# Post-norm tail of each layer: mean square folded in two halves, first half of the gain product done earlier, and the final row block updated and stored in two column halves

A Trainium2 kernel in raw Bass, reviewed for correctness before it was run.

## The reference

~~~python
import math
import jax
import jax.numpy as jnp
from jax import lax
import numpy as np
D_MODEL = 1024
BATCH = 1
SEQ = 512
DEPTH = 2
A_HEADS = 4
A_NOPE = 64
A_ROPE = 32
A_V = 64
Q_LORA = 192
KV_LORA = 128
ROPE_THETA = 10000.0
B_HEADS = 4
B_DIM = 64
DILATED_PATTERNS = ((128, 1), (512, 4), (2048, 16))
DIL_BLOCK = 128
C_HEADS = 4
C_DIM = 64
IDX_HEADS = 8
IDX_DIM = 32
IDX_TOPK_MAX = 256
D_HEADS = 4
D_QK = 32
D_V = 64
BRANCH_WIDTH = 256
MIX_WIDTH = 4 * BRANCH_WIDTH
NUM_BUCKETS = 32
MAX_DISTANCE = 2048
BIAS_HEADS = B_HEADS + C_HEADS + D_HEADS
Q_BLOCK = 128
NEG_INF = -1e30
EPS = 1e-6
SPLIT_SIZES = (
    Q_LORA, KV_LORA, A_ROPE, BRANCH_WIDTH,
    BRANCH_WIDTH, BRANCH_WIDTH, BRANCH_WIDTH, BRANCH_WIDTH,
    BRANCH_WIDTH, BRANCH_WIDTH, BRANCH_WIDTH, IDX_HEADS * IDX_DIM, IDX_DIM, IDX_HEADS, BRANCH_WIDTH,
    2 * D_HEADS * D_QK, 2 * D_HEADS * D_QK, D_HEADS * D_V, BRANCH_WIDTH,
)
IN_COLS = sum(SPLIT_SIZES)
kernel_name = "hybrid_mla_dilated_dsa_diff_parallel_heads"
def rms_norm(x, g):
    xf = x.astype(jnp.float32)
    y = xf * lax.rsqrt(jnp.mean(xf * xf, axis=-1, keepdims=True) + EPS)
    return (y * g.astype(jnp.float32)).astype(x.dtype)
def t5_bucket(rel):
    n = jnp.maximum(rel, 0)
    max_exact = NUM_BUCKETS // 2
    nf = jnp.maximum(n, max_exact).astype(jnp.float32)
    large = max_exact + (jnp.log(nf / max_exact) / math.log(MAX_DISTANCE / max_exact)
                         * (NUM_BUCKETS - max_exact)).astype(jnp.int32)
    large = jnp.minimum(large, NUM_BUCKETS - 1)
    return jnp.where(n < max_exact, n, large)
def rope_tables(seq):
    inv = ROPE_THETA ** (-jnp.arange(0, A_ROPE, 2, dtype=jnp.float32) / A_ROPE)
    ang = jnp.arange(seq, dtype=jnp.float32)[:, None] * inv[None, :]
    return jnp.cos(ang), jnp.sin(ang)
def apply_rope(x, cos, sin):
    half = x.shape[-1] // 2
    x1, x2 = x[..., :half], x[..., half:]
    return jnp.concatenate([x1 * cos - x2 * sin, x1 * sin + x2 * cos], axis=-1).astype(x.dtype)
def to_blocks(a, nb):
    return jnp.moveaxis(a.reshape((a.shape[0], nb, Q_BLOCK) + a.shape[2:]), 1, 0)
def from_blocks(a):
    a = jnp.moveaxis(a, 0, 1)
    return a.reshape((a.shape[0], a.shape[1] * a.shape[2]) + a.shape[3:])
def mla_branch(c_q, c_kv, k_rope, q_norm, kv_norm, w_uq, w_ukv, cos, sin):
    bsz, seq, _ = c_q.shape
    q = (rms_norm(c_q, q_norm) @ w_uq).reshape(bsz, seq, A_HEADS, A_NOPE + A_ROPE)
    q_nope = q[..., :A_NOPE]
    q_rope = apply_rope(q[..., A_NOPE:], cos[:, None, :], sin[:, None, :])
    kv = (rms_norm(c_kv, kv_norm) @ w_ukv).reshape(bsz, seq, A_HEADS, A_NOPE + A_V)
    k_nope, v = kv[..., :A_NOPE], kv[..., A_NOPE:]
    k_rope = apply_rope(k_rope, cos, sin)
    scale = (A_NOPE + A_ROPE) ** -0.5
    keys = jnp.arange(seq)
    def block(args):
        qn, qr, t0 = args
        t = t0 + jnp.arange(Q_BLOCK)
        s = (jnp.einsum('bqhd,bshd->bhqs', qn, k_nope)
             + jnp.einsum('bqhd,bsd->bhqs', qr, k_rope)).astype(jnp.float32) * scale
        s = jnp.where(keys[None, :] <= t[:, None], s, NEG_INF)
        p = jax.nn.softmax(s, axis=-1).astype(v.dtype)
        return jnp.einsum('bhqs,bshd->bqhd', p, v)
    nb = seq // Q_BLOCK
    o = lax.map(block, (to_blocks(q_nope, nb), to_blocks(q_rope, nb), jnp.arange(nb) * Q_BLOCK))
    return from_blocks(o).reshape(bsz, seq, A_HEADS * A_V)
def dilated_pattern(q, k, v, table, window, dilation):
    bsz, seq, heads, dim = q.shape
    n = seq // dilation
    span = window // dilation
    blk = min(DIL_BLOCK, n)
    nb = -(-n // blk)
    n_pad = nb * blk
    def to_classes(a):
        a = jnp.swapaxes(a.reshape(bsz, n, dilation, heads, dim), 1, 2)
        a = jnp.pad(a, ((0, 0), (0, 0), (0, n_pad - n), (0, 0), (0, 0)))
        return a.reshape(bsz, dilation, nb, blk, heads, dim)
    def with_prev(a):
        prev = jnp.pad(a, ((0, 0), (0, 0), (1, 0), (0, 0), (0, 0), (0, 0)))[:, :, :-1]
        return jnp.concatenate([prev, a], axis=3)
    qc = to_classes(q)
    kc = with_prev(to_classes(k))
    vc = with_prev(to_classes(v))
    rel = jnp.arange(blk)[:, None] + blk - jnp.arange(2 * blk)[None, :]
    bias = jnp.transpose(table[t5_bucket(rel * dilation)], (0, 2, 1))
    in_band = ((rel >= 0) & (rel <= span))[None, :, None, :]
    has_prev = (jnp.arange(nb)[:, None, None, None] > 0) | (jnp.arange(2 * blk)[None, None, None, :] >= blk)
    mask = in_band & has_prev
    s = jnp.einsum('brnqhd,brnkhd->brnqhk', qc, kc).astype(jnp.float32) * (dim ** -0.5)
    s = jnp.where(mask, s + bias, NEG_INF)
    m = jnp.max(s, axis=-1)
    p = jnp.exp(s - m[..., None])
    l = jnp.sum(p, axis=-1)
    o = jnp.einsum('brnqhk,brnkhd->brnqhd', p, vc.astype(jnp.float32)) / l[..., None]
    def from_classes(a):
        a = a.reshape((bsz, dilation, n_pad) + a.shape[4:])[:, :, :n]
        return jnp.swapaxes(a, 1, 2).reshape((bsz, seq) + a.shape[3:])
    return from_classes(o), from_classes(m), from_classes(l)
def dilated_branch(q, k, v, table):
    bsz, seq, _ = q.shape
    q, k, v = (a.reshape(bsz, seq, B_HEADS, B_DIM) for a in (q, k, v))
    outs = [dilated_pattern(q, k, v, table, w, d) for (w, d) in DILATED_PATTERNS]
    o = jnp.stack([r[0] for r in outs])
    m = jnp.stack([r[1] for r in outs])
    l = jnp.stack([r[2] for r in outs])
    wts = l * jnp.exp(m - jnp.max(m, axis=0, keepdims=True))
    y = jnp.sum(wts[..., None] * o, axis=0) / jnp.sum(wts, axis=0)[..., None]
    return y.reshape(bsz, seq, BRANCH_WIDTH).astype(q.dtype)
def sparse_branch(q, k, v, q_idx, k_idx, w_idx, table, k_top):
    bsz, seq, _ = q.shape
    q = q.reshape(bsz, seq, C_HEADS, C_DIM)
    k = k.reshape(bsz, seq, C_HEADS, C_DIM)
    v = v.reshape(bsz, seq, C_HEADS, C_DIM)
    q_idx = q_idx.reshape(bsz, seq, IDX_HEADS, IDX_DIM)
    keys = jnp.arange(seq)
    gather = jax.vmap(lambda kb, ib: kb[ib])
    def block(args):
        qb, qib, wb, t0 = args
        t = t0 + jnp.arange(Q_BLOCK)
        logit = jnp.einsum('bqhd,bsd->bqhs', qib, k_idx).astype(jnp.float32) * (IDX_DIM ** -0.5)
        score = jnp.einsum('bqhs,bqh->bqs', jax.nn.relu(logit), wb.astype(jnp.float32)) * (IDX_HEADS ** -0.5)
        score = jnp.where(keys[None, None, :] <= t[None, :, None], score, NEG_INF)
        _, idx = lax.top_k(score, k_top)
        k_sel = gather(k, idx)
        v_sel = gather(v, idx)
        s = jnp.einsum('bqhd,bqkhd->bhqk', qb, k_sel).astype(jnp.float32) * (C_DIM ** -0.5)
        rel = t[None, :, None] - idx
        bias = jnp.transpose(table[t5_bucket(rel)], (0, 3, 1, 2))
        s = jnp.where((rel >= 0)[:, None], s + bias, NEG_INF)
        p = jax.nn.softmax(s, axis=-1).astype(v.dtype)
        return jnp.einsum('bhqk,bqkhd->bqhd', p, v_sel)
    nb = seq // Q_BLOCK
    o = lax.map(block, (to_blocks(q, nb), to_blocks(q_idx, nb), to_blocks(w_idx, nb),
                        jnp.arange(nb) * Q_BLOCK))
    return from_blocks(o).reshape(bsz, seq, BRANCH_WIDTH)
def diff_branch(q, k, v, lam_params, subln, table, lambda_init):
    bsz, seq, _ = q.shape
    q = q.reshape(bsz, seq, D_HEADS, 2, D_QK)
    k = k.reshape(bsz, seq, D_HEADS, 2, D_QK)
    v = v.reshape(bsz, seq, D_HEADS, D_V)
    lp = lam_params.astype(jnp.float32)
    lam = jnp.exp(jnp.sum(lp[0] * lp[1])) - jnp.exp(jnp.sum(lp[2] * lp[3])) + lambda_init
    keys = jnp.arange(seq)
    def block(args):
        qb, t0 = args
        t = t0 + jnp.arange(Q_BLOCK)
        s = jnp.einsum('bqhmd,bshmd->bmhqs', qb, k).astype(jnp.float32) * (D_QK ** -0.5)
        rel = t[:, None] - keys[None, :]
        bias = jnp.transpose(table[t5_bucket(rel)], (2, 0, 1))
        s = jnp.where(rel >= 0, s + bias, NEG_INF)
        p = jax.nn.softmax(s, axis=-1)
        a = p[:, 0] - lam * p[:, 1]
        return jnp.einsum('bhqs,bshd->bqhd', a.astype(v.dtype), v)
    nb = seq // Q_BLOCK
    o = from_blocks(lax.map(block, (to_blocks(q, nb), jnp.arange(nb) * Q_BLOCK)))
    o = rms_norm(o, subln) * (1.0 - lambda_init)
    return o.reshape(bsz, seq, BRANCH_WIDTH)
def setup_inputs(seed: int = 0) -> dict:
    key = jax.random.key(seed)
    ks = jax.random.split(key, 12)
    nrm = jax.random.normal
    return {
        "x": nrm(ks[0], (BATCH, SEQ, D_MODEL), jnp.float32),
        "w_in": nrm(ks[1], (DEPTH, D_MODEL, IN_COLS), jnp.float32) * D_MODEL ** -0.5,
        "w_out": nrm(ks[2], (DEPTH, MIX_WIDTH, D_MODEL), jnp.float32) * MIX_WIDTH ** -0.5,
        "norm_pre": 1.0 + 0.05 * nrm(ks[3], (DEPTH, D_MODEL), jnp.float32),
        "norm_post": 1.0 + 0.05 * nrm(ks[4], (DEPTH, D_MODEL), jnp.float32),
        "mla_q_norm": 1.0 + 0.05 * nrm(ks[5], (DEPTH, Q_LORA), jnp.float32),
        "mla_kv_norm": 1.0 + 0.05 * nrm(ks[6], (DEPTH, KV_LORA), jnp.float32),
        "mla_w_uq": nrm(ks[7], (DEPTH, Q_LORA, A_HEADS * (A_NOPE + A_ROPE)), jnp.float32) * Q_LORA ** -0.5,
        "mla_w_ukv": nrm(ks[8], (DEPTH, KV_LORA, A_HEADS * (A_NOPE + A_V)), jnp.float32) * KV_LORA ** -0.5,
        "diff_lambda": 0.1 * nrm(ks[9], (DEPTH, 4, D_QK), jnp.float32),
        "diff_subln": 1.0 + 0.05 * nrm(ks[10], (DEPTH, D_V), jnp.float32),
        "rel_bias": 0.5 * nrm(ks[11], (NUM_BUCKETS, BIAS_HEADS), jnp.float32),
    }
def reference(x, w_in, w_out, norm_pre, norm_post, mla_q_norm, mla_kv_norm, mla_w_uq, mla_w_ukv,
              diff_lambda, diff_subln, rel_bias):
    seq = x.shape[1]
    cos, sin = rope_tables(seq)
    k_top = min(IDX_TOPK_MAX, seq // 4)
    bias_b = rel_bias[:, :B_HEADS]
    bias_c = rel_bias[:, B_HEADS:B_HEADS + C_HEADS]
    bias_d = rel_bias[:, B_HEADS + C_HEADS:]
    split_at = np.cumsum(SPLIT_SIZES)[:-1].tolist()
    h = x
    for layer in range(DEPTH):
        u = rms_norm(h, norm_pre[layer])
        proj = u @ w_in[layer]
        (a_cq, a_ckv, a_kr, a_g,
         b_q, b_k, b_v, b_g,
         c_q, c_k, c_v, c_qi, c_ki, c_wi, c_g,
         d_q, d_k, d_v, d_g) = jnp.split(proj, split_at, axis=-1)
        y_a = mla_branch(a_cq, a_ckv, a_kr, mla_q_norm[layer], mla_kv_norm[layer],
                         mla_w_uq[layer], mla_w_ukv[layer], cos, sin) * jax.nn.silu(a_g)
        y_b = dilated_branch(b_q, b_k, b_v, bias_b) * jax.nn.silu(b_g)
        y_c = sparse_branch(c_q, c_k, c_v, c_qi, c_ki, c_wi, bias_c, k_top) * jax.nn.silu(c_g)
        lambda_init = 0.8 - 0.6 * math.exp(-0.3 * layer)
        y_d = diff_branch(d_q, d_k, d_v, diff_lambda[layer], diff_subln[layer], bias_d,
                          lambda_init) * jax.nn.silu(d_g)
        y = jnp.concatenate([y_a, y_b, y_c, y_d], axis=-1) @ w_out[layer]
        h = h + rms_norm(y, norm_post[layer])
    return h
_drawn_inputs = setup_inputs
def setup_inputs(seed=0):
    import zlib
    import numpy as np
    out = dict(_drawn_inputs(seed))
    spreads = {}
    factors = {'mla_q_norm': 3.823}
    for name, (base, spread) in spreads.items():
        noise = np.random.default_rng([zlib.crc32(name.encode()), seed]).standard_normal(out[name].shape)
        drawn = base * np.exp(spread * noise) if base else spread * noise
        out[name] = jnp.asarray(drawn.astype(out[name].dtype))
    for name, factor in factors.items():
        out[name] = (out[name] * factor).astype(out[name].dtype)
    return out
~~~

## The kernel before

This version passed the check below.

Parts that the change does not touch are left out, as marked.

~~~python
from contextlib import ExitStack
import numpy as np
import concourse.bass as bass
from concourse import mybir
F32 = mybir.dt.float32
F32R = mybir.dt.float32r
ALU = mybir.AluOpType
ACT = mybir.ActivationFunctionType
AX_X = mybir.AxisListType.X
P = 128
DEPTH, SEQ, DM = 2, 512, 1024
NB = SEQ // P
KC = DM // P
HD = 64
HEADS = 4
A_QK, A_ROPE, QL, KVL = 96, 32, 192, 128
IDXH, DQK = 8, 32
TOPK = 128
NEG = -1e30
MARK = -3.0e38
EPS = 1e-6
BUCKETS = 32
A_LOADS = 11
TABLE_W = SEQ + P
OFF = {}
# ... lines 26 to 31 left out
IN_COLS = _at
GROUPS = [
# ... lines 34 to 50 left out
NGI = len(GROUPS)
NGO = 4
NG = NGI + NGO
GO_W = DM // NGO
GW = 264
GI = {g[0]: i for i, g in enumerate(GROUPS)}
WIDTH = [sum(w for _, w in g[1]) for g in GROUPS] + [GO_W] * NGO
SLOTS = 3
SEL_BLOCKS = (3, 2, 1)
N_CONSTS = 13
TOPK_ROUNDS = 3 * TOPK // 8
BRANCHES = "DBCA"
JOBS = [(b, h) for b in BRANCHES for h in range(HEADS)]
NJ = len(JOBS)
MAPS = [2 if b == "D" else 1 for b, _ in JOBS]
PV_JOBS = [(j,) for j in range(HEADS)] + [(j, j + 1) for j in range(HEADS, NJ, 2)]
PV_OF = {j: i for i, jobs in enumerate(PV_JOBS) for j in jobs}
NPV = len(PV_JOBS)
A_Q, A_KV = NPV, NPV + 1
WID = [P * (q + 1) for q in range(NB)]
POFF = [P * q * (q + 1) // 2 for q in range(NB)]
PACK = POFF[-1] + WID[-1]
TOFF = [sum(P * (NB - k) for k in range(kb)) for kb in range(NB)]
HEAD_UNITS = [("u", 0), ("u", 1), ("unit", "cv", 0), ("u", 2), ("unit", "cv", 1), ("u", 3), ("unit", "cv", 2),
              ("unit", "cv", 3)]
FIRST_START = [("hmean", 0), ("hnorm", 0), ("u", 0), ("hmean", 1), ("half", 0), ("hnorm", 1), ("hmean", 2), ("u", 1),
               ("unit", "cv", 0), ("hnorm", 2), ("hmean", 3), ("half", 1), ("u", 2), ("unit", "cv", 1), ("hnorm", 3),
               ("half", 2), ("u", 3), ("unit", "cv", 2), ("half", 3), ("unit", "cv", 3)]
NEXT_START = [
# ... lines 80 to 85 left out
SCHEDULE = """
# ... lines 87 to 118 left out
STEPS = layer_steps()
WIDE_ORDER = [s[1] for s in STEPS if s[0] == "wide"]
NWIDE = len(WIDE_ORDER)
# ... lines 122 to 130 left out
SEQUENCE = sequence()
# ... lines 132 to 150 left out
UNIT_AT, UNIT_READER, UNIT_HIGH, UNIT_TURNED = {}, [], [], []
# ... lines 152 to 156 left out
NU = len(UNIT_READER)
# ... lines 158 to 163 left out
ROOTS = [(l, s) for l, s in SEQUENCE if s[0] in ("hmean", "dsquares", "aroot", "y")]
ROOT_AT = {r: i for i, r in enumerate(ROOTS)}
def y_count(l, c, tb):
    return l * NGO * NB + (c * NB + tb + 1 if c < 2 else 2 * NB + 2 * tb + c - 1)
NS_IDX = IDXH * (NB - 1)
NSJ = NB * sum(MAPS)
S_AT = [NB * sum(MAPS[:j]) for j in range(NJ + 1)]
NS = NS_IDX + NSJ
STACKED = [("qi", 0), ("qi", 1), ("dq", 0), ("dq", 1), ("dk", 0), ("dk", 1)]
STACK_DMAS = 3
STACK_AT = {("unit", "qi", 1): 0, ("unit", "dq", 0): 1, ("unit", "dq", 1): 2, ("unit", "dv", 3): 3,
            ("unit", "dk", 1): 4, ("unit", "gd", 0): 5}
MIX_ORDER = [6, 7, 2, 3, 4, 5, 0, 1]
EARLY = 4
# ... lines 178 to 191 left out
LOW_KS = 2
CONVERT_AFTER = {3: 3, 5: 5}
def convert_steps():
    at = {("u", 2): [1], ("unit", "cv", 3): [2], ("y01",): [NGI + 3], ("y", 0): [NG]}
    for g in range(3, NGI + 3):
        freed = next(i for i, s in enumerate(STEPS) if group_ended_by(s) == g - SLOTS)
        cost = 0
        for s in STEPS[freed + 1:]:
# ... lines 200 to 204 left out
CONVERT_AT = convert_steps()
LAST_UNIT = [UNIT_AT[s] for g in range(NGI) for s in STEPS if group_ended_by(s) == g]
def trunk(nc, x, w_in, w_out, norm_pre, norm_post, mla_q_norm, mla_kv_norm, mla_w_uq, mla_w_ukv,
          diff_lambda, diff_subln, rel_bias, onehot, headrows, rope_in, turn_kr_in, ident_in, out):
    lam_init = [0.8 - 0.6 * float(np.exp(-0.3 * l)) for l in range(DEPTH)]
    h_dram = nc.dram_tensor("h_dram", [SEQ, DM], F32, kind="Internal").ap()
    parts_dram = nc.dram_tensor("parts_dram", [2, P, 2, SEQ], F32, kind="Internal").ap()
    strips_dram = nc.dram_tensor("strips_dram", [13, P, SEQ], F32, kind="Internal").ap()
    asum_dram = nc.dram_tensor("asum_dram", [2, SEQ], F32, kind="Internal").ap()
    table_dram = nc.dram_tensor("table_dram", [13, TABLE_W], F32, kind="Internal").ap()
    with ExitStack() as ctx:
# ... lines 216 to 224 left out
        KB = 1024
# ... lines 226 to 257 left out
        values = [at(f"values{i}", f"values{i}", [P, NB, HEADS * HD], F32) for i in range(2)]
        hX = at("hX", "X", [P, NB, DM], F32)
        qidx = at("qidx", "X", [P, IDXH, SEQ], F32R)
        dqk = [at(f"dqk{c}", "YX"[c], [P, 2, 4, SEQ], F32R) for c in range(2)]
        cqk = at("cqk", "X", [P, 2, 2, 2, SEQ], F32R)
        bqk = at("bqk", "Y", [P, 2, 2, 2, SEQ], F32R)
        aqk = at("aqk", "Y", [P, 2, HEADS, SEQ], F32)
        yg = at("yg", "Y", [P, NB, DM], F32)
        staging = at("staging", "staging", [P, 2, 2, SEQ], F32R)
        odsq = at("odsq", "staging", [P, NB, 2, HD], F32)
# ... lines 268 to 290 left out
        rowkv = at("rowkv", "select", [P, SEQ], F32, skip=2 * KB)
        u = [at(f"u{i}", f"probs{i}", [P, DM], F32) for i in range(2)]
        waste = at("waste", "probs2", [P, DM], F32)
        gpre = at("gpre", "turned0", [P, DM], F32)
        grow = at("grow", "turned0", [1, DM], F32)
        ones_row = at("ones_row", "turned1", [1, P], F32)
        gpost = at("gpost", "turned1", [P, DM], F32)
        hot = at("hot", "Y", [34, TABLE_W], F32)
        heads13 = at("heads13", "Y", [34, 13], F32, skip=3 * KB)
        table = at("table", "Y", [13, TABLE_W], F32, skip=4 * KB)
        lamin = at("lamin", "Y", [P, DEPTH, 4, DQK], F32, skip=8 * KB)
        lampr = at("lampr", "Y", [P, DEPTH, 2, DQK], F32, skip=10 * KB)
        wide = [at(f"wide{i}", "wide", [P, NB, 2, HD], F32, skip=2 * KB * i) for i in range(2)]
        tiny_at = [arena["small"]]
        def tiny(name, shape):
            n = (4 * int(np.prod(shape[1:])) + 31) // 32 * 32
            t = nc.alloc_sbuf_tensor_at(name, shape, F32, offset=tiny_at[0])
            tiny_at[0] += n
            assert tiny_at[0] <= top[0]
            return t
        ident = tiny("ident", [P, P])
        turn_kr = tiny("turn_kr", [P, HD])
        wi = tiny("wi", [P, NB, IDXH])
        best = tiny("best", [P, 8])
        negmax = tiny("negmax", [P, 4, 2, NB])
        sums = tiny("sums", [P, 4, 2, NB])
        inv = tiny("inv", [P, 4, 2, NB])
        coef = tiny("coef", [P, 4, NB])
        sumsq = tiny("sumsq", [P, NB])
        ysq = tiny("ysq", [P, NB, 2])
        dsum = tiny("dsum", [P, 2 * NB])
        means = tiny("means", [P, 2, 8])
        roots = tiny("roots", [P, len(ROOTS), 8])
        minus_half = tiny("minus_half", [P, 8])
        asum = tiny("asum", [P, 2, NB])
        lamdot = tiny("lamdot", [P, DEPTH, 2])
        neglam = tiny("neglam", [P, DEPTH])
        subln = tiny("subln", [P, DEPTH])
        gq = tiny("gq", [P, DEPTH, 2])
        gkv = tiny("gkv", [P, DEPTH])
        bank = ctx.enter_context(nc.psum_tensor("bank", [P, 8, 512], F32))
        WORK, SCORE, TURN, PV = 0, 2, 5, 7
        gspread = bank[:, TURN:TURN + 2, :].rearrange("p b c -> p (b c)")
        def unit_bank(n):
            l, i = divmod(n, NU)
            if UNIT_TURNED[i]:
                return SCORE + i % 2
            if i == NU - 1:
                return WORK + 1
            return WORK + (l * (NU - sum(UNIT_TURNED)) + i - sum(UNIT_TURNED[:i])) % 2
        def sem(name):
            return ctx.enter_context(nc.semaphore(name))
        consts_loaded, ident_loaded = sem("consts_loaded"), sem("ident_loaded")
        lam_dots = sem("lam_dots")
        table_ready, table_copied, table_stored = sem("table_ready"), sem("table_copied"), sem("table_stored")
        pool_ready, strips_stored = sem("pool_ready"), sem("strips_stored")
        strips_loaded = [sem(f"strips_loaded{h}") for h in range(HEADS)]
        mask_loaded = sem("mask_loaded")
        h_loaded = [sem(f"h_loaded{t}") for t in range(NB)]
        h_updated, h_stored = sem("h_updated"), sem("h_stored")
        gpre_loaded, gpost_loaded, a_loaded = sem("gpre_loaded"), sem("gpost_loaded"), sem("a_loaded")
        w_loaded = [sem(f"w_loaded{i}") for i in range(SLOTS)]
        w_high_done, w_low_done = sem("w_high_done"), sem("w_low_done")
        half_loaded, half_high, half_low = sem("half_loaded"), sem("half_high"), sem("half_low")
        grow_loaded, gspread_ready = sem("grow_loaded"), sem("gspread_ready")
        squares_summed, means_ready, roots_ready = sem("squares_summed"), sem("means_ready"), sem("roots_ready")
        u_ready = sem("u_ready")
        unit_ready, high_written = sem("unit_ready"), sem("high_written")
# ... lines 359 to 361 left out
        scores_ready, relu_done, index_added = sem("scores_ready"), sem("relu_done"), sem("index_added")
        select_done, bias_ready = sem("select_done"), sem("bias_ready")
        shifted, exp_done, probs_ready = sem("shifted"), sem("exp_done"), sem("probs_ready")
        asum_stored, asum_loaded = sem("asum_stored"), sem("asum_loaded")
        inv_ready, wide_ready = sem("inv_ready"), sem("wide_ready")
        turn_ready, turn_emptied = sem("turn_ready"), sem("turn_emptied")
        pv_ready, pv_emptied = sem("pv_ready"), sem("pv_emptied")
        od_ready, lat_squared = sem("od_ready"), sem("lat_squared")
        row_ready = sem("row_ready")
        lat_high, lat_split = sem("lat_high"), sem("lat_split")
        mix_high, mix_low = sem("mix_high"), sem("mix_low")
        y_ready, y_squared, y_emptied = sem("y_ready"), sem("y_squared"), sem("y_emptied")
        wa_high, wa_split = sem("wa_high"), sem("wa_split")
        vector_step, lam_exp = sem("vector_step"), sem("lam_exp")
        out_stored = sem("out_stored")
        def wait_unit_emptied(eng, n):
            who = UNIT_READER[n % NU]
            eng.wait_ge(emptied_by[who], emptied(n, who))
        def wait_w_loaded(eng, g):
            eng.wait_ge(w_loaded[g % SLOTS], 16 * sum(len(GROUPS[i % NG][1]) if i % NG < NGI else 1
                                                      for i in range(g % SLOTS, g + 1, SLOTS)))
        def wait_w_used(eng, g):
            l, i = divmod(g, NG)
            if i < NGI:
                eng.wait_ge(unit_ready, l * NU + LAST_UNIT[i] + 1)
            else:
                eng.wait_ge(y_ready, y_count(l, i - NGI, NB - 1))
        def jobs_scored(l, j):
            return l * NSJ + S_AT[j + 1]
        def gate_of(i):
            br, h = JOBS[PV_JOBS[i][0]]
            return 2 * "ABC".index(br) + h // 2
        def wait_gated(eng, l, k):
            if k >= 6:
                eng.wait_ge(emptied_by["dve"], emptied(l * NU + UNIT_AT[("dnorm", k - 6)], "dve"))
            else:
                j = {2: 5, 3: 7, 4: 9, 5: 11, 0: 13, 1: 15}[k]
                eng.wait_ge(pv_emptied, l * NPV + PV_OF[j] + 1)
        ctx.enter_context(nc.allow_non_contiguous_dma(reason="norm weights of a few hundred elements, turned"))
        block = ctx.enter_context(nc.Block())
        @block.sync
        def _(sp):
            def load_group(g):
                if g >= DEPTH * NG:
                    return
                l, i = divmod(g, NG)
                if g >= SLOTS:
                    wait_w_used(sp, g - SLOTS)
                if i < NGI:
                    c = 0
                    for first, n in GROUPS[i][1]:
                        sp.dma_start(w_raw[:, g % SLOTS, :, c:c + n],
                                     w_in[l, :, first:first + n].rearrange("(k p) c -> p k c", p=P)
                                     ).then_inc(w_loaded[g % SLOTS], 16)
                        c += n
# ... lines 417 to 424 left out
            for tb in range(NB):
                sp.dma_start(hX[:, tb, :], x[0, tb * P:(tb + 1) * P, :]).then_inc(h_loaded[tb], 16)
                if tb == 0:
                    sp.dma_start(ident[:], ident_in).then_inc(ident_loaded, 16)
                    for half, done in enumerate((half_loaded, w_loaded[0])):
                        ks, c = slice(4 * half, 4 * half + 4), 0
                        for first, n in GROUPS[0][1]:
                            rows = w_in[0, 4 * P * half:4 * P * (half + 1), first:first + n]
# ... lines 433 to 442 left out
            sp.dma_start(lamin[:].rearrange("p l f d -> p (l f d)"),
                         spread(diff_lambda, DEPTH * 4 * DQK)).then_inc(consts_loaded, 16)
            for half in range(2):
                sp.dma_start(subln[half * HD:(half + 1) * HD, :],
# ... lines 447 to 453 left out
            STRIP_ROW = {"B": 0, "C": 4, "D": 8}
# ... lines 455 to 460 left out
            for l, step in SEQUENCE:
# ... lines 462 to 471 left out
                if step in STACK_AT:
                    s = STACK_AT[step]
                    name, c = STACKED[s]
                    if s == 0 and l > 0:
                        sp.wait_ge(h_stored, 16 * NB * l)
                    if c == 1 and name != "qi":
                        sp.wait_ge(scores_ready, l * NS + NS_IDX // (2 if name == "dq" else 1))
                    sp.wait_ge(parts_stored[s % 2], 16 * (3 * l + s // 2 + 1))
                    for r, part in enumerate((0, 1, 0) if name == "dk" else (0, 0, 1)):
                        rows = slice(DQK * r, DQK * (r + 1))
                        dst = qidx[rows, 4 * c:4 * c + 4, :] if name == "qi" else dqk[c][rows, int(name == "dk"), :, :]
                        src = parts_dram[s % 2, :, part, :].rearrange("(m p) t -> p m t", p=DQK)
# ... lines 484 to 523 left out
                    for i in range(2):
                        sp.dma_start(asum_dram[i:i + 1, :], arow[HD * i:HD * i + 1, :]).then_inc(asum_stored, 16)
                if step == ("aload",):
                    sp.wait_ge(asum_stored, 32 * (l + 1))
                    if l > 0:
                        sp.wait_ge(means_ready, ROOT_AT[l - 1, ("aroot",)] + 1)
                    for i in range(2):
                        sp.dma_start(asum[:, i, :], asum_dram[i].rearrange("(t p) -> p t", p=P)
                                     ).then_inc(asum_loaded, 16)
                if step == ("norm", 12):
                    sp.wait_ge(shifted, jobs_scored(l, 11))
                    src = x[0] if l == 0 else h_dram
                    for tb in range(NB):
                        sp.dma_start(hX[:, tb, :], src[tb * P:(tb + 1) * P, :]).then_inc(h_loaded[tb], 16)
                if step == ("norm", 15) and l + 1 < DEPTH:
                    sp.wait_ge(pv_ready, (l + 1) * NPV)
                    sp.dma_start(gpre[:], spread(norm_pre[1:2, :], DM)).then_inc(gpre_loaded, 16)
                if step == ("y01",):
                    sp.wait_ge(pv_ready, (l + 1) * NPV)
                    sp.dma_start(gpost[:], spread(norm_post[l:l + 1, :], DM)).then_inc(gpost_loaded, 16)
                    for c in range(2):
                        load_group(l * NG + NGI + c + SLOTS)
                if step[0] == "hupdate":
                    tb = step[1]
                    if tb == NB - 1:
                        for c in range(2, NGO):
                            load_group(l * NG + NGI + c + SLOTS)
                    sp.wait_ge(h_updated, l * NB + tb + 1)
                    if l + 1 < DEPTH:
                        sp.dma_start(h_dram[tb * P:(tb + 1) * P, :], hX[:, tb, :]).then_inc(h_stored, 16)
                    else:
                        sp.dma_start(out[0, tb * P:(tb + 1) * P, :], hX[:, tb, :]).then_inc(out_stored, 16)
            sp.wait_ge(out_stored, 16 * NB)
            sp.wait_ge(h_stored, 16 * NB * (DEPTH - 1))
        @block.gpsimd
        def _(pool):
            nc.gpsimd.memset(minus_half[:], -0.5)
            nc.gpsimd.memset(ones_row[:], 1.0).then_inc(pool_ready, 1)
            nc.gpsimd.memset(ones[:], 1.0).then_inc(pool_ready, 1)
            def low(g):
                if g >= DEPTH * NG:
                    return
                if g == 1:
                    pool.wait_ge(w_low_done, 1)
                w = WIDTH[g % NG]
                s = g % SLOTS
                for k in range(0, KC, LOW_KS):
                    if k % 4 == 0:
                        pool.wait_ge(w_high_done, 2 * g + k // 4)
                    ks = slice(k, k + LOW_KS)
                    ins = nc.gpsimd.tensor_tensor(w_low[:, s, ks, 0:w], w_raw[:, s, ks, 0:w],
                                                  w_high[:, s, ks, 0:w].bitcast(F32), ALU.subtract)
                ins.then_inc(w_low_done, 1)
            def root(r):
                pool.wait_ge(means_ready, r + 1)
                n = 1 if ROOTS[r][1][0] in ("y", "hmean") else 8
                nc.gpsimd.tensor_tensor(roots[:, r, 0:n], means[:, r % 2, 0:n], minus_half[:, 0:n], ALU.pow
                                        ).then_inc(roots_ready, 1)
            pool.wait_ge(pool_ready, 2)
            for l, step in SEQUENCE:
# ... lines 584 to 587 left out
                if step[0] == "fill":
# ... lines 589 to 594 left out
                    for q in range(1, NB):
                        ins = nc.gpsimd.tensor_tensor(buf[:, POFF[q]:POFF[q] + WID[q]],
                                                      strips[:, h, SEQ - WID[q]:SEQ],
                                                      select[:, POFF[q] - P:POFF[q] - P + WID[q]], ALU.add)
                    ins.then_inc(bias_ready, 1)
        @block.scalar
        def _(act):
            relus = [0]
            def high(g):
                if g >= DEPTH * NG:
                    return
                wait_w_loaded(act, g)
                w = WIDTH[g % NG]
                for half in range(2):
                    ks = slice(4 * half, 4 * half + 4)
                    nc.scalar.activation(w_high[:, g % SLOTS, ks, 0:w], w_raw[:, g % SLOTS, ks, 0:w], ACT.Copy
                                         ).then_inc(w_high_done, 1)
            squared = {squares_summed: 0, y_squared: 0}
            def waste_free(done):
                for what, n in squared.items():
# ... lines 615 to 617 left out
            def square_h(l, tb):
# ... lines 619 to 621 left out
                else:
                    act.wait_ge(h_updated, (l - 1) * NB + tb + 1)
                nc.scalar.activation(waste[:], hX[:, tb, :], ACT.Square, accum_out=sumsq[:, tb:tb + 1]
                                     ).then_inc(squares_summed, 1)
            def square_y(l, tb, half):
                waste_free(y_squared)
                act.wait_ge(y_ready, y_count(l, 2 * half + 1, tb))
                nc.scalar.activation(waste[:, 0:512], bank[:, 2 * tb + half, :], ACT.Square,
                                     accum_out=ysq[:, tb, half:half + 1]).then_inc(y_squared, 1)
            def high_u(l, tb):
                for half in range(2):
# ... lines 633 to 637 left out
            for l, step in SEQUENCE:
# ... lines 639 to 643 left out
                if (l, step) in ((0, ("hnorm", 0)), (0, ("u", 0))):
                    half = int(kind == "u")
                    ks, w = slice(4 * half, 4 * half + 4), WIDTH[0]
                    act.wait_ge(w_loaded[0] if half else half_loaded, 16 * len(GROUPS[0][1]))
                    nc.scalar.activation(w_high[:, 0, ks, 0:w], w_raw[:, 0, ks, 0:w], ACT.Copy
# ... lines 649 to 805 left out
        def _(dve):
            steps = [0]
            def after(ins):
                steps[0] += 1
                ins.then_inc(vector_step, 1)
                dve.wait_ge(vector_step, steps[0])
            relus = [0]
            def mean_h(l, tb):
# ... lines 814 to 817 left out
                nc.vector.tensor_scalar(means[:, r % 2, 0:1], sumsq[:, tb:tb + 1], 1.0 / DM, EPS, ALU.mult, ALU.add
                                        ).then_inc(means_ready, 1)
            def norm_h(l, tb):
                r = ROOT_AT[l, ("hmean", tb)]
# ... lines 822 to 841 left out
            def lambda_dots():
                pair = lamin[:].rearrange("p l (e t) d -> p l e t d", t=2)
                after(nc.vector.tensor_tensor(lampr[:], pair[:, :, :, 0, :], pair[:, :, :, 1, :], ALU.mult))
                nc.vector.tensor_reduce(lamdot[:], lampr[:], AX_X, ALU.add).then_inc(lam_dots, 1)
            def lambdas():
                dve.wait_ge(lam_exp, 1)
# ... lines 848 to 874 left out
            for l, step in SEQUENCE:
# ... lines 876 to 922 left out
                if kind == "idx":
                    h = step[1]
                    for q in SEL_BLOCKS:
# ... lines 926 to 933 left out
                        nc.vector.scalar_tensor_tensor(row, probs[relus[0] % 4][:, 0:WID[q]], wi[:, q, h:h + 1],
                                                       before, ALU.mult, ALU.add).then_inc(index_added, 1)
                        relus[0] += 1
                if kind == "topk":
# ... lines 938 to 941 left out
                if kind == "topk" and step[2] == TOPK_ROUNDS:
                    nc.vector.tensor_scalar(select[:], select[:], 0.5 * MARK, NEG, ALU.is_gt, ALU.mult
                                            ).then_inc(select_done, 1)
                if kind == "scores":
# ... lines 946 to 953 left out
                    for i in range(step[2], step[3]):
# ... lines 955 to 960 left out
                        nc.vector.tensor_tensor_reduce(sl, bank[:, SCORE + n % 3, 0:WID[q]], bias, -1.0, 3.0e38,
                                                       ALU.add, ALU.min, negmax[:, j % 4, m, q:q + 1]
                                                       ).then_inc(shifted, 1)
                if kind == "norm":
                    normalise(l, step[1])
                if step == ("spread", A_Q):
# ... lines 967 to 970 left out
                    nc.vector.tensor_copy(rowq[0:HD, :], b[0:HD, :])
                    nc.vector.tensor_tensor(rowq[HD:P, :], b[HD:P, :], rope[HD:P, :], ALU.mult
                                            ).then_inc(emptied_by["dve"], 1)
                if kind == "spread" and step[1] < NPV:
# ... lines 975 to 977 left out
                    dve.wait_ge(unit_ready, n + 1)
                    nc.vector.tensor_tensor(gate[:, k, :], bank[:, unit_bank(n), :], gate[:, k, :], ALU.mult
                                            ).then_inc(emptied_by["dve"], 1)
                if kind == "pv":
# ... lines 982 to 984 left out
                    if br == "D":
                        if h % 2 == 0 and (h > 0 or l > 0):
                            dve.wait_ge(unit_ready, (l if h else l - 1) * NU + UNIT_AT[("dnorm", 0 if h else 1)] + 1)
                        nc.vector.tensor_tensor(od[:, :, h % 2, :],
                                                bank[:, PV, 0:NB * HD].rearrange("p (t d) -> p t d", d=HD),
                                                inv[:, j % 4, 0, :].unsqueeze(2).to_broadcast([P, NB, HD]),
                                                ALU.mult).then_inc(pv_emptied, 1)
                    else:
                        k = gate_of(step[1])
                        wait_unit_emptied(dve, l * NU + UNIT_AT[("spread", step[1])])
                        nc.vector.scalar_tensor_tensor(gate[:, k, :], bank[:, PV, :], 0.5, gate[:, k, :],
                                                       ALU.mult, ALU.mult).then_inc(pv_emptied, 1)
                if kind == "dsquares":
                    r = ROOT_AT[l, step]
                    dve.wait_ge(pv_emptied, l * NPV + 2 * step[1] + 2)
                    after(nc.vector.tensor_tensor(odsq[:], od[:], od[:], ALU.mult))
                    after(nc.vector.tensor_reduce(dsum[:].rearrange("p (t h) -> p t h", h=2), odsq[:], AX_X, ALU.add))
                    nc.vector.tensor_scalar(means[:, r % 2, :], dsum[:], 1.0 / HD, EPS, ALU.mult, ALU.add
                                            ).then_inc(means_ready, 1)
                if kind == "dscale":
                    r = ROOT_AT[l, ("dsquares", step[1])]
                    dve.wait_ge(roots_ready, r + 1)
                    nc.vector.tensor_tensor(od[:], od[:],
                                            roots[:, r, :].rearrange("p (t h) -> p t h", h=2).unsqueeze(3)
                                            .to_broadcast([P, NB, 2, HD]), ALU.mult).then_inc(od_ready, 1)
                if kind == "dnorm":
                    n = l * NU + UNIT_AT[step]
                    k = 6 + step[1]
                    dve.wait_ge(unit_ready, n + 1)
                    nc.vector.scalar_tensor_tensor(gate[:, k, :], bank[:, unit_bank(n), :], subln[:, l:l + 1],
                                                   gate[:, k, :], ALU.mult, ALU.mult).then_inc(emptied_by["dve"], 1)
                if kind == "aweights":
                    for chunk in range(2):
                        dve.wait_ge(wa_high, 3 * l + chunk + 1)
                        nc.vector.scalar_tensor_tensor(wuq_low[:, chunk], wuq[:, chunk], gq[:, l, chunk:chunk + 1],
                                                       wuq_high[:, chunk].bitcast(F32), ALU.mult, ALU.subtract)
                    dve.wait_ge(wa_high, 3 * l + 3)
                    nc.vector.scalar_tensor_tensor(wukv_low[:], wukv[:], gkv[:, l:l + 1], wukv_high[:].bitcast(F32),
                                                   ALU.mult, ALU.subtract).then_inc(wa_split, 1)
                if kind == "aroot":
                    r = ROOT_AT[l, step]
                    dve.wait_ge(asum_loaded, 32 * (l + 1))
                    after(nc.vector.tensor_scalar(means[:, r % 2, 0:4], asum[:, 0, :], 1.0 / QL, EPS, ALU.mult, ALU.add))
                    nc.vector.tensor_scalar(means[:, r % 2, 4:8], asum[:, 1, :], 1.0 / KVL, EPS, ALU.mult, ALU.add
                                            ).then_inc(means_ready, 1)
                if kind == "asplit":
                    dve.wait_ge(lat_high, 3 * l + 1)
# ... lines 1032 to 1037 left out
                                            ).then_inc(lat_split, 1)
                if kind == "aq":
                    n = l * NU + UNIT_AT[step]
                    dve.wait_ge(unit_ready, n + 1)
                    if step[1] == 0:
                        dve.wait_ge(scores_ready, l * NS + NS_IDX + S_AT[2 * HEADS])
                        wait_unit_emptied(dve, l * NU + UNIT_AT[("spread", A_Q)])
                    nc.vector.tensor_tensor(aqk[:, 0, step[1], :], bank[:, unit_bank(n), :], rowq[:], ALU.mult
                                            ).then_inc(emptied_by["dve"], 1)
                if kind == "ak":
                    n = l * NU + UNIT_AT[step]
                    dve.wait_ge(unit_ready, n + 1)
                    if step[1] == 0:
                        wait_unit_emptied(dve, l * NU + UNIT_AT[("spread", A_KV)])
                    for half in range(2):
                        rows = slice(HD * half, HD * (half + 1))
                        ins = nc.vector.tensor_tensor(aqk[0:HD, 1, 2 * step[1] + half, :], bank[rows, unit_bank(n), :],
                                                      rowkv[rows, :], ALU.mult)
                    ins.then_inc(emptied_by["dve"], 1)
                if kind == "mix":
                    k = step[1]
                    dve.wait_ge(mix_high, l * KC + MIX_ORDER.index(k) + 1)
                    nc.vector.tensor_tensor(mix[:, 1, k, :], gate[:, k, :], mix[:, 0, k, :].bitcast(F32),
                                            ALU.subtract).then_inc(mix_low, 1)
                if kind == "y":
                    tb = step[1]
                    r = ROOT_AT[l, step]
                    dve.wait_ge(y_squared, (l + 1) * NB + l * NB + tb + 1)
                    dve.wait_ge(roots_ready, r - 1)
                    after(nc.vector.tensor_tensor(dsum[:, 0:1], ysq[:, tb, 0:1], ysq[:, tb, 1:2], ALU.add))
                    nc.vector.tensor_scalar(means[:, r % 2, 0:1], dsum[:, 0:1], 1.0 / DM, EPS,
                                            ALU.mult, ALU.add).then_inc(means_ready, 1)
                if kind == "hupdate":
                    tb = step[1]
                    r = ROOT_AT[l, ("y", tb)]
                    if tb == 0:
                        dve.wait_ge(gpost_loaded, 16 * (l + 1))
                    nc.vector.tensor_tensor(yg[:, tb, :], bank[:, 2 * tb:2 * tb + 2, :].rearrange("p b c -> p (b c)"),
                                            gpost[:], ALU.mult).then_inc(y_emptied, 1)
                    dve.wait_ge(roots_ready, r + 1)
                    dve.wait_ge(y_emptied, l * NB + tb + 1)
                    dve.wait_ge(h_loaded[tb], 16 * (l + 2))
                    nc.vector.scalar_tensor_tensor(hX[:, tb, :], yg[:, tb, :], roots[:, r, 0:1], hX[:, tb, :],
                                                   ALU.mult, ALU.add).then_inc(h_updated, 1)
        @block.tensor
        def _(pe):
            def work_bank(n):
                before = n - 1
                while before >= 0 and unit_bank(before) != unit_bank(n):
                    before -= 1
                if before >= 0:
                    wait_unit_emptied(pe, before)
                return bank[:, unit_bank(n), :]
            def score_bank(l, i):
                n = l * NS + i
                if n >= 3:
                    ll, ii = divmod(n - 3, NS)
                    if ii < NS_IDX:
                        pe.wait_ge(relu_done, ll * NS_IDX + ii + 1)
                    else:
                        pe.wait_ge(shifted, ll * NSJ + ii - NS_IDX + 1)
                return bank[:, SCORE + n % 3, :]
            def turn_in(l, tb):
                n = l * NU + UNIT_AT[("u", tb)]
                pe.wait_ge(u_ready, l * NB + tb + 1)
                if l > 0 and tb == 0:
                    pe.wait_ge(y_emptied, (l - 1) * NB + 2)
                for half in range(2):
                    b = work_bank(n + half)
                    for k in range(4):
                        c = (4 * half + k) * P
# ... lines 1109 to 1114 left out
            def output(l, c, tb, first=0, last=KC):
                g = l * NG + NGI + c
                s = g % SLOTS
                pe.wait_ge(w_low_done, g + 1)
                ts = slice(tb * P, (tb + 1) * P)
                b = bank[:, 2 * tb + c // 2, (c % 2) * GO_W:(c % 2 + 1) * GO_W]
                for i in range(first, last):
# ... lines 1122 to 1135 left out
            for l, step in SEQUENCE:
                kind = step[0]
                if kind == "half":
# ... lines 1139 to 1146 left out
                    b = work_bank(l * NU + UNIT_AT[("unit", "cv", tb)])
                    ts = slice(tb * P, (tb + 1) * P)
                    for k in range(4):
                        three(b[:, 0:WIDTH[0]], uT[:, 0, k, ts], uT[:, 1, k, ts], w_high[:, s, k, 0:WIDTH[0]],
# ... lines 1151 to 1160 left out
                if kind == "unit":
# ... lines 1162 to 1170 left out
                    for k in range(4 if name == "cv" else 0, KC):
                        if token:
                            ts = slice(c * P, (c + 1) * P)
                            ins = three(b[:, 0:w], uT[:, 0, k, ts], uT[:, 1, k, ts], w_high[:, s, k, 0:w],
                                        w_low[:, s, k, 0:w], k == 0, k == KC - 1)
                        else:
                            cs = slice(c * P, (c + 1) * P)
                            ins = three(b, w_high[:, s, k, cs], w_low[:, s, k, cs], uT[:, 0, k, :], uT[:, 1, k, :],
                                        k == 0, k == KC - 1)
                    ins.then_inc(unit_ready, 1)
                if kind == "idx":
                    h = step[1]
                    if h == 0:
# ... lines 1184 to 1186 left out
                        else:
                            pe.wait_ge(y_emptied, l * NB)
                    if h % 4 == 0:
                        pe.wait_ge(stack_loaded[h // 4], 16 * STACK_DMAS * (l + 1))
                    for i, q in enumerate(SEL_BLOCKS):
                        b = score_bank(l, h * 3 + i)
                        nc.tensor.matmul(b[:, 0:WID[q]], qidx[0:96, h, q * P:(q + 1) * P], kidx[0:96, 0:WID[q]],
                                         start=True, stop=True).then_inc(scores_ready, 1)
                if kind == "scores":
# ... lines 1196 to 1207 left out
                    for i in range(step[2], step[3]):
                        m, q = divmod(i, NB)
                        b = score_bank(l, NS_IDX + S_AT[j] + i)[:, 0:WID[q]]
                        qs, ks = slice(q * P, (q + 1) * P), slice(0, WID[q])
                        if br == "D":
                            st = dqk[h // 2]
# ... lines 1214 to 1225 left out
                if kind == "turn":
                    j, kb = step[1:]
                    jj = l * NJ + j
                    if kb == 0:
                        if JOBS[j][0] == "D":
                            pe.wait_ge(probs_ready, l * HEADS + j + 1)
                        if j == 0 and l > 0:
                            pe.wait_ge(y_emptied, l * NB)
                    buf = probs[probs_buffers(j)[0]]
                    t = jj * NB + kb
# ... lines 1236 to 1343 left out
_INS = ["x", "w_in", "w_out", "norm_pre", "norm_post", "mla_q_norm", "mla_kv_norm", "mla_w_uq", "mla_w_ukv",
# ... lines 1345 to 1376 left out
def kernel(**inputs):
# ... lines 1378 to 1381 left out
    for name, a in [(n, inputs[n]) for n in _INS] + list(constants().items()):
        a = np.ascontiguousarray(a)
        arrays[f"in_{name}"] = a
        args.append(nc.dram_tensor(f"in_{name}", a.shape, mybir.dt.from_np(a.dtype), kind="ExternalInput").ap())
    args.append(nc.dram_tensor("out_h", (1, SEQ, DM), F32, kind="ExternalOutput").ap())
# ... lines 1387 to 1390 left out
~~~

## The change

The change shortens the tail of each layer. While the tensor engine still makes the second half of a row block of y, the vector engine folds the first half's sum of squares into `ymean` and multiplies the first 512 columns by `gpost`. One fused instruction then adds the second half's share to give the mean, and `hupdate` has only the second 512 columns left to multiply. For the last block of the last layer the residual update is cut into two column halves, so the first half's store overlaps the second half's update.

~~~diff
--- before.py
+++ after.py
@@ -317,8 +317,9 @@
         inv = tiny("inv", [P, 4, 2, NB])
         coef = tiny("coef", [P, 4, NB])
         sumsq = tiny("sumsq", [P, NB])
         ysq = tiny("ysq", [P, NB, 2])
+        ymean = tiny("ymean", [P, NB])
         dsum = tiny("dsum", [P, 2 * NB])
         means = tiny("means", [P, 2, 8])
         roots = tiny("roots", [P, len(ROOTS), 8])
         minus_half = tiny("minus_half", [P, 8])
@@ -385,8 +386,10 @@
             if i < NGI:
                 eng.wait_ge(unit_ready, l * NU + LAST_UNIT[i] + 1)
             else:
                 eng.wait_ge(y_ready, y_count(l, i - NGI, NB - 1))
+        def update_columns(l, tb):
+            return [slice(0, 512), slice(512, DM)] if (l, tb) == (DEPTH - 1, NB - 1) else [slice(0, DM)]
         def jobs_scored(l, j):
             return l * NSJ + S_AT[j + 1]
         def gate_of(i):
             br, h = JOBS[PV_JOBS[i][0]]
@@ -547,14 +550,15 @@
                     tb = step[1]
                     if tb == NB - 1:
                         for c in range(2, NGO):
                             load_group(l * NG + NGI + c + SLOTS)
-                    sp.wait_ge(h_updated, l * NB + tb + 1)
-                    if l + 1 < DEPTH:
-                        sp.dma_start(h_dram[tb * P:(tb + 1) * P, :], hX[:, tb, :]).then_inc(h_stored, 16)
-                    else:
-                        sp.dma_start(out[0, tb * P:(tb + 1) * P, :], hX[:, tb, :]).then_inc(out_stored, 16)
-            sp.wait_ge(out_stored, 16 * NB)
+                    for i, cols in enumerate(update_columns(l, tb)):
+                        sp.wait_ge(h_updated, l * NB + tb + i + 1)
+                        if l + 1 < DEPTH:
+                            sp.dma_start(h_dram[tb * P:(tb + 1) * P, cols], hX[:, tb, cols]).then_inc(h_stored, 16)
+                        else:
+                            sp.dma_start(out[0, tb * P:(tb + 1) * P, cols], hX[:, tb, cols]).then_inc(out_stored, 16)
+            sp.wait_ge(out_stored, 16 * (NB + 1))
             sp.wait_ge(h_stored, 16 * NB * (DEPTH - 1))
         @block.gpsimd
         def _(pool):
             nc.gpsimd.memset(minus_half[:], -0.5)
@@ -1061,25 +1065,29 @@
                                             ALU.subtract).then_inc(mix_low, 1)
                 if kind == "y":
                     tb = step[1]
                     r = ROOT_AT[l, step]
-                    dve.wait_ge(y_squared, (l + 1) * NB + l * NB + tb + 1)
+                    dve.wait_ge(y_squared, 2 * l * NB + tb + 1)
+                    if tb == 0:
+                        dve.wait_ge(gpost_loaded, 16 * (l + 1))
+                    after(nc.vector.tensor_scalar(ymean[:, tb:tb + 1], ysq[:, tb, 0:1], 1.0 / DM, EPS,
+                                                  ALU.mult, ALU.add))
+                    nc.vector.tensor_tensor(yg[:, tb, 0:512], bank[:, 2 * tb, :], gpost[:, 0:512], ALU.mult)
+                    dve.wait_ge(y_squared, (2 * l + 1) * NB + tb + 1)
                     dve.wait_ge(roots_ready, r - 1)
-                    after(nc.vector.tensor_tensor(dsum[:, 0:1], ysq[:, tb, 0:1], ysq[:, tb, 1:2], ALU.add))
-                    nc.vector.tensor_scalar(means[:, r % 2, 0:1], dsum[:, 0:1], 1.0 / DM, EPS,
-                                            ALU.mult, ALU.add).then_inc(means_ready, 1)
+                    nc.vector.scalar_tensor_tensor(means[:, r % 2, 0:1], ysq[:, tb, 1:2], 1.0 / DM, ymean[:, tb:tb + 1],
+                                                   ALU.mult, ALU.add).then_inc(means_ready, 1)
                 if kind == "hupdate":
                     tb = step[1]
                     r = ROOT_AT[l, ("y", tb)]
-                    if tb == 0:
-                        dve.wait_ge(gpost_loaded, 16 * (l + 1))
-                    nc.vector.tensor_tensor(yg[:, tb, :], bank[:, 2 * tb:2 * tb + 2, :].rearrange("p b c -> p (b c)"),
-                                            gpost[:], ALU.mult).then_inc(y_emptied, 1)
+                    nc.vector.tensor_tensor(yg[:, tb, 512:DM], bank[:, 2 * tb + 1, :], gpost[:, 512:DM], ALU.mult
+                                            ).then_inc(y_emptied, 1)
                     dve.wait_ge(roots_ready, r + 1)
                     dve.wait_ge(y_emptied, l * NB + tb + 1)
                     dve.wait_ge(h_loaded[tb], 16 * (l + 2))
-                    nc.vector.scalar_tensor_tensor(hX[:, tb, :], yg[:, tb, :], roots[:, r, 0:1], hX[:, tb, :],
-                                                   ALU.mult, ALU.add).then_inc(h_updated, 1)
+                    for cols in update_columns(l, tb):
+                        nc.vector.scalar_tensor_tensor(hX[:, tb, cols], yg[:, tb, cols], roots[:, r, 0:1],
+                                                       hX[:, tb, cols], ALU.mult, ALU.add).then_inc(h_updated, 1)
         @block.tensor
         def _(pe):
             def work_bank(n):
                 before = n - 1
~~~

## The check

The check is the build for the chip, then a run in the instruction-level simulator with its race detector on. The run must end, and the outputs must be finite and agree with the reference within bounds. The ways it can end:

A. it passes
B. a data race: two accesses to the same memory (SBUF, PSUM or DRAM) that nothing orders, a PSUM bank conflict among them
C. a semaphore race: a wait that different increments can meet, or an increment or clear that is not ordered with a wait and can change what the wait sees
D. deadlock or hang: instructions wait on each other for ever, whether the build finds the cycle, the simulator stops, or the run times out
E. NaN or inf turns up in an output or on the way
F. wrong values: finite, but they differ from the reference by more than the check allows
G. a read of memory that was never written or still holds another tile's data, or an access out of bounds
H. the build refuses the kernel: no space, an operand or instruction that the hardware rules do not allow, or a check of the builder such as low-precision accumulation
I. the chip stops the program with an error

## The review, before the run

**Count on `y_squared`.** The old wait was `(l + 1) * NB + l * NB + tb + 1`, which is `(2l+1)*NB + tb + 1`. The new second wait has the same value. It fits an ACT order of four half-0 squares, then four half-1 squares, per layer.

The new first wait, `2 * l * NB + tb + 1`, is 1..4 in layer 0 and 9..12 in layer 1, which are the half-0 squares. The ACT call sites are not shown. However, `square_y` waits on `y_count(l, 2 * half + 1, tb)`, where half 0 needs counts 5..8 and half 1 needs 10, 12, 14, 16. That agrees with this order.

**PSUM.** The early multiply reads bank `2 * tb`. Columns c=0 and c=1 of that block are finished, because the half-0 square waited for c=1. The ACT read of the bank is finished too. PE is now on odd banks `2 * tb + 1`, and ACT squares those. No two engines share a bank here.

PE reuses the banks only behind `y_emptied`, still raised once per block by the second multiply. The first multiply precedes it on the same in-order engine. The code already relies on a last instruction's increment covering earlier ones, as in `ak` and `aweights`.

**`yg` in region Y.** The first half is now written before `hupdate`. The previous occupant is `aqk`, read by PE for the A scores. The chain DVE ← `y_squared` ← `y_ready` ← PE orders the write after those reads, since the c=1 output follows every score matmul. In the next layer, the DMAs into Y come after `sp.wait_ge(h_stored, 16 * NB * l)`, so after the last `yg` read.

**Read after write on the vector engine.** The Trainium skill's page "VectorE: DVE Perf Modes" says program order alone does not make this safe.
- `ymean` is written through `after(...)`, which waits on `vector_step`.
- The first half of `yg` has no increment of its own. Its reader sits behind `dve.wait_ge(y_emptied, l * NB + tb + 1)`, met by a later instruction of the same engine.

**`gpost`.** Its wait moves to `y` with tb 0, before the first use. SP issues that load in `y01` after only `pv_ready`, ahead of that step's group loads. Nothing there depends on `y`, so no cycle forms. The last read is still in `hupdate` 3, so reuse of `turned1` is unchanged.

**`means` and `roots`.** The slot is `r % 2`. `roots_ready >= r - 1` means root r-2 has been read. There is still one `means_ready` per root.

**`h_updated` and the stores.** Layer 0 gives 1..4. Layer 1 gives 5, 6, 7, then 8 and 9. SP waits `l * NB + tb + i + 1`, which is 8 and 9 for the last block. ACT waits on this semaphore only for the previous layer's blocks, at most 4. `out_stored` receives 3 + 2 = 5 DMAs, or 80, and the final wait is `16 * (NB + 1)` = 80. `h_stored` stays at 64. The first half's store reads columns 0:512 while DVE writes 512:1024, so they are disjoint.

**Numerics and operands.** `ymean` is sq0/DM + EPS, and the fused form adds sq1/DM, so EPS enters once. Each multiply has one PSUM operand, and `scalar_tensor_tensor` with an immediate is already used. `ysq` halves are separate elements, and `ymean` is written before it is read. `dsum` is left to `dsquares`.

**Space.** `ymean` costs 32 bytes in the small region. Summing the `tiny` calls, with 22 roots at 32 bytes each, gives 2464 bytes before and 2496 after. The limit in `assert tiny_at[0] <= top[0]` is set in lines not shown. A round 2.5 KB or 3 KB would hold it; an exact fit would stop the build.

**Least trusted.** The small region's unseen size comes first, then the unseen ACT order of the half-0 squares.

Chances: A 87%, B 4%, C 1%, D 2%, E 0.5%, F 1.5%, G 0.5%, H 3%, I 0.5%.

Forecast: A

## The result

The version passed the check. It also gave the right result on a Trainium2 chip.

## Which parts matter

Each of these was run through the same check:

- the change without its part at lines 551 to 556 (from `sp.wait_ge(h_updated, l * NB + tb + 1)`) of the kernel before: failed with a data race ("RaceCondition: Single-core race (core 0) / READ(hX_63) without proper synchronization with prior op WRITE(hX_63) which is DVE instruction #874, but this READ is only synchronized with DVE instructions through #873. The current op is SDMA packets on HWDGE queue of SP (qSPDynamicHW) engines 0,1,2,3,4,5,6,7,8,9,10,11,12,13,14,15 (#191 on engine 0). / Prior Instruction I-3749 : DVE TensorScalarPtr out=[dt.float32@hX_63_set+3584:[[4096, 128], [1, 512]]] in=[dt.float32@yg_70_set+3584:[[4096, 128], [1, 512]], dt.float32@roots_124_set+168:[[176, 128], [1, 1]], d")
- the change without its part at lines 1065 to 1069 (from `dve.wait_ge(y_squared, (l + 1) * NB + l * NB + tb + 1)`) of the kernel before: read memory that it had not written, or went out of bounds ("RuntimeError: Attempt to read data for sbuf tensor yg_70 (id: 27) accessed memory that's potentially conflicting with /   - aqk_69 (line 224, ")
- the change without its part at lines 1073 to 1076 (from `if tb == 0:`) of the kernel before: failed with a data race ("RaceCondition: Single-core race (core 0) / WRITE(yg_70) without proper synchronization with prior op WRITE(yg_70) which is DVE instruction #425, but this WRITE is only synchronized with DVE instructions through #424. / Prior Instruction I-2898 : DVE TensorTensor wait:S[vector_step]>=118 out=[dt.float32@yg_70_set:[[4096, 128], [1, 512]]] in=[dt.float32@bank_set:[[4096, 128], [1, 512]], dt.float32@gpost_103_set:[[1024, 128], [1, 512]]] op=AluOpType.mult ")

## Why

The change holds because each split operation has matching edits on both sides. The three runs with a part left out show three of those pairings.

**The two-part update and its stores.** `update_columns` gives two slices only for `(DEPTH - 1, NB - 1)`. `h_updated` therefore reaches 4 in layer 0, then 5, 6, 7 for blocks 0 to 2 of layer 1, and 8 and 9 for the halves of block 3. SP waits `l * NB + tb + i + 1`, which is 8 and then 9, and stores only the matching `cols`.

With the SP part reverted, one wait at 8 released a store of the whole row. The detector reported DVE write #874 as unordered, with SP synchronised only through #873. That write's offset, 3584, is 3·1024 + 512, the second half of block 3. The revert also took back the `out_stored` total. In the new code, five stores give 80 and the wait is `16 * (NB + 1)`, also 80. Five stores with a wait at 64 was not run.

**The first half of `yg`.** It is now written in `y`, and `hupdate` writes only `yg[:, tb, 512:DM]`. Without the `y` part, columns 0:512 had no writer, and the reading update met bytes that still belonged to `aqk`.

Without the `hupdate` part, the old full-width multiply wrote the first half again. The detector reported WRITE against WRITE on `yg_70`, both on DVE: #425 with synchronisation only through #424. The prior write has no offset and 512 columns, so it is the first half of block 0. The check does not accept engine order alone for overlapping writes on DVE. The kept code escapes because the halves are disjoint.

**The unsignalled multiply.** The first multiply raises no semaphore. Its reader stands behind `dve.wait_ge(y_emptied, l * NB + tb + 1)`, raised by the later second multiply on the same engine. It also stands behind `roots_ready`, which follows the `means_ready` raised by the fused instruction, itself later than the first multiply. The reports speak of being synchronised "through" an instruction number, which fits a later increment covering earlier instructions. Dropping that wait was not run.

**Early use of the PSUM bank.** The first multiply waits `y_squared` at `2 * l * NB + tb + 1`. `square_y` for half 0 waits for column group c = 1 of that block, so bank `2 * tb` is complete and already read by ACT. PE may still be writing elsewhere, for example c = 1 of a later block or an odd bank; neither is this bank. PE's reuse still waits on `y_emptied`, raised once per block by the second multiply.

**Early use of regions.** A c = 1 output sums over the A branch's columns, so it is complete only after the A score matmuls, and `aqk` is finished before `yg` overwrites it. `gpost` is now first read in `y`, and its wait moved there. Dropping that wait alone was not run; the second run lacked it too, but the failure it reported was on `yg`.

**The mean.** `after(...)` makes `ymean` visible before the fused instruction reads it, and EPS enters once. `roots_ready >= r - 1` still protects the two `means` slots. Dropping `after` was not run.

**Space.** The `tiny` sizes sum to 2464 bytes before and 2496 after, using 22 roots. The `roots` row of 176 floats in the report confirms 22·8. The build passed, so the 32 bytes fit.

The evidence does not show the ACT call order for the half-0 squares directly, how far the values are from the bounds, or whether the tail became shorter.

## On a chip

A pass in the simulator leaves real timing open; the Trainium skill's pages "PSUM — Partial Sum Buffer" and "VectorE: DVE Perf Modes" report two engines meeting in one PSUM bank and a Vector instruction reading an earlier one's output too soon on silicon. Here the version is also reported to give the right result on a Trainium2 chip, but nothing shown says how many executes that covers.

## The review in hindsight

The forecast was right. Two steps decided it. One was the count of `h_updated`, "8 and 9 for the last block", matched to SP's waits and to five stores against 80. The other was finding that the first half of `yg`, which has no increment, is read behind the `y_emptied` wait. The first run bears out the former; the second shows that the first half needs its new writer in `y`.

One statement is too strong: "PE is now on odd banks `2 * tb + 1`". The wait proves that c = 1 of this block is done, not c = 1 of later blocks. In layer 0 `y_count` numbers c = 1 of the four blocks as 5 to 8, so after block 0's square PE may still be writing bank 2 or a later even bank. The conclusion stands because those are other banks, but the argument should have compared block numbers.

The review also never says that the two multiplies write disjoint columns of `yg`. The third run turns on exactly that: an overlapping write on DVE with no covering wait between the two is reported as a race. Comparing `yg[:, tb, 0:512]` with `yg[:, tb, 512:DM]` closes it.

The space count of 2496 bytes was correct, and naming the unseen limit as least trusted was fair.

## What to carry to other kernels

When one instruction is split into two, check every consumer's wait and slice against the new increments and ranges: a store that kept the old wait was released by the first half and raced with the second. Check that the new pieces cover the old range exactly once, since a missing half left another buffer's bytes to be read and a doubled half raced with itself on one engine. For a piece without its own increment, find the wait or explicit drain that stands before its reader, and for a wait check that it is raised by a later compute instruction of the same engine, as `y_emptied` is here, or by another engine that had itself waited for such an instruction, as `roots_ready` is.
